# A change to a kernel

A Trainium2 kernel in Tile. Each change is traced through the code before it is run; then its result is given, and at the end why.

## The inputs

From the reference program:

~~~python
D_MODEL = 1024
BATCH = 1
SEQ = 512
DEPTH = 2
HEAD_DIM = 64
GMLP_WIDTH = D_MODEL // 4
GMLP_GROUPS = GMLP_WIDTH // HEAD_DIM
GMLP_CHUNK = 128
DSA_WIDTH = 3 * D_MODEL // 8
DSA_HEADS = DSA_WIDTH // HEAD_DIM
DSA_PATTERNS = ((128, 1), (512, 4), (2048, 16))
DSA_BLOCK = 64
GDN_WIDTH = D_MODEL - GMLP_WIDTH - DSA_WIDTH
GDN_HEADS = GDN_WIDTH // HEAD_DIM
GDN_CONV = 5
GDN_CHUNK = 64
ROT_DIM = HEAD_DIM // 4
ROPE_THETA = 500000.0
N_EXPERTS = 16
D_EXPERT = D_MODEL
EC_CAPACITY = 2
PLE_DIM = 256
NORM_EPS = 1e-6
MASK_VALUE = -1e30
IN_SPLITS = (GMLP_WIDTH, GMLP_WIDTH, DSA_WIDTH, DSA_WIDTH, DSA_WIDTH,
             3 * GDN_WIDTH, GDN_WIDTH, 2 * GDN_HEADS, 2 * GDN_HEADS)
IN_WIDTH = sum(IN_SPLITS)
MIX_WIDTH = GMLP_WIDTH + DSA_WIDTH + GDN_WIDTH
kernel_name = 'hybrid_bidir_encoder_block'
F32 = jnp.float32
~~~

The reference program's inputs, by name, type and shape:

~~~text
x: float32 [1, 512, 1024]
p: float32 [2, 1, 512, 256]
positions: int32 [1, 512]
g_mix: float32 [2, 1024]
w_in: float32 [2, 1024, 3224]
ln_v_g: float32 [2, 4, 64]
ln_v_b: float32 [2, 4, 64]
w_s: float32 [2, 4, 128, 128]
b_s: float32 [2, 4, 128]
q_norm_g: float32 [2, 64]
k_norm_g: float32 [2, 64]
conv_w: float32 [2, 5, 1152]
a_log: float32 [2, 2, 6]
dt_bias: float32 [2, 2, 6]
o_norm_g: float32 [2, 64]
w_out: float32 [2, 1024, 1024]
g_ffn: float32 [2, 1024]
w_router: float32 [2, 1024, 16]
w_e_gate: float32 [2, 16, 1024, 1024]
w_e_up: float32 [2, 16, 1024, 1024]
w_e_down: float32 [2, 16, 1024, 1024]
w_ple: float32 [2, 256, 1024]
g_ple: float32 [2, 1024]
g_ple_gate: float32 [2, 1024]
w_ple_gate: float32 [2, 1024, 1024]
~~~

## The kernel

This version passes the check below. Parts that the changes do not touch are left out, as marked.

~~~python
import math
from collections import deque
from contextlib import ExitStack
from itertools import chain
import numpy as np
import concourse.bass as bass
import concourse.tile as tile
from concourse import mybir
F32 = mybir.dt.float32
F32R = mybir.dt.float32r
I32 = mybir.dt.int32
AF = mybir.ActivationFunctionType
ALU = mybir.AluOpType
AX = mybir.AxisListType
PSUM = bass.MemoryType.PSUM
DRAM = bass.MemoryType.DRAM
D = 1024
S = 512
DEPTH = 2
NT = S // 128
KD = D // 128
HD = 64
GH = 6
AH = 6
NE = 16
CAP = 64
C = 32
NCH = S // C
EPS = 1e-6
THETA = 500000.0
C_AU, C_BQ, C_CQ, C_GATE, C_A = 0, 512, 1664, 2816, 3200
SLOTS = 12
P1 = 4
OWED = 0.5
INIT = 3
FILLS = (1.9, 1.5, 1.1)
QKV_BLOCKS = ((4, 5), (2, 3), (0, 1), (6, 7), (8,))
WO_COLS = ((0, 384), (384, 384), (768, 256))
def shape_constants():
    r = np.arange(128)
    same = (r[:, None] // C) == (r[None, :] // C)
    loc = r % C
    b = np.arange(C)
    parts = {}
    parts["ident"] = np.eye(128)
    parts["iota"] = np.broadcast_to(np.arange(1, CAP + 1)[None, :], (128, CAP))
    parts["mgt"] = same & (r[:, None] > r[None, :])
    parts["mlt"] = same & (r[:, None] < r[None, :])
    parts["cmask"] = np.stack([loc[:, None] <= b[None, :], loc[:, None] >= b[None, :]], 1)
    parts["negm"] = np.stack([np.where(b[None, :] >= loc[:, None], 0.0, -30000.0),
                              np.where(b[None, :] <= loc[:, None], 0.0, -30000.0)], 1)
    lane = np.arange(64)
    eg = np.zeros((128, 2, 2, 2, 64))
    ci = np.zeros((128, 4, 64))
    for half in range(2):
        for par in range(2):
            inc = (r // C) == (2 * half + par)
            eg[:, half, 0, par] = inc[:, None] & (loc[:, None] <= lane[None, :] % C)
            eg[:, half, 1, par] = inc[:, None] & (loc[:, None] >= lane[None, :] % C)
    for c in range(4):
        ci[:, c] = ((r // C) == c)[:, None]
    parts["egm"] = eg
    parts["cim"] = ci
    parts["bones"] = np.stack([r < 64, r >= 64], 1)
    parts["invf"] = np.broadcast_to(
        (np.float32(THETA) ** (-np.arange(8, dtype=np.float32) * np.float32(2.0) / np.float32(16)))[None, :], (128, 8))
    parts["upto"] = r[:, None] <= r[None, :]
    parts["ones"] = np.ones((128, 128))
    off, cols = {}, []
    o = 0
    for k, v in parts.items():
        v = np.asarray(v, np.float32).reshape(128, -1)
        off[k] = (o, v.shape[1])
        cols.append(v)
        o += v.shape[1]
    d = np.abs(r[:, None] - (np.arange(S + 384)[None, :] - 384))
    cnt = (d <= 64).astype(np.int64) + ((d % 4 == 0) & (d <= 256)) + (d % 16 == 0)
    am = np.where(cnt > 0, np.log(np.maximum(cnt, 1)), -1e30).astype(np.float32)
    return np.ascontiguousarray(np.concatenate(cols, 1)), off, am
CONST, COFF, AMASK = shape_constants()
CROUTE = CONST.shape[1] - 256
CKEEP = 128 + CAP
PP = {"conv": (0, 45), "b_s": (45, 4), "qk_g": (49, 2), "g_ffn": (51, 8), "g_pg": (59, 8)}
PPW = 67
PR = {"ln_g": (0, 256), "ln_b": (256, 256), "q_g": (512, 64), "k_g": (576, 64), "o_g": (640, 64),
      "a_log": (704, 12), "dt": (716, 12), "g_ple": (728, 1024), "g_mix": (1752, 1024)}
PRW = 2776
def rr_(ap):
    return ap.bitcast(F32R)
class K:
    def __init__(self, ctx, tc, A, out, dbg=None, layers=DEPTH, stop=None):
        self.ctx, self.tc, self.nc, self.A, self.out = ctx, tc, tc.nc, A, out
        self.dbg = dbg or {}
        self.layers = layers
        self.stop = stop
        self.halves = None
        self.cp = ctx.enter_context(tc.tile_pool(name="const", bufs=1))
        self.ps = ctx.enter_context(tc.tile_pool(name="ps", bufs=1, space=PSUM))
    def mark(self, label):
        pass
    def tap(self, name, ap):
        if name in self.dbg:
            self.nc.sync.dma_start(self.dbg[name], ap)
    def pb(self, shape, name, dtype=F32):
        return self.ps.tile(shape, dtype, tag="b", name=name, bufs=2)
    def pc(self, shape, name, dtype=F32):
        return self.ps.tile(shape, dtype, tag="c", name=name, bufs=2)
    def pg(self, shape, name, dtype=F32):
        return self.ps.tile(shape, dtype, tag="g", name=name, bufs=4)
    def slot(self, name):
        return self.cp.tile([128, 2048], F32, tag="slot", name=name, bufs=SLOTS)
    def gslot(self, name):
        return self.cp.tile([128, 2048], F32, tag="gslot", name=name, bufs=2)
    def half(self, name):
        if self.halves is None:
            tv = self.slot(name)
            self.halves = tv[:, 1024:]
            r = tv[:, 0:1024]
        else:
            r, self.halves = self.halves, None
        return r.rearrange("p (k n) -> p k n", k=4)
    def small(self, shape, name, bufs=1):
        return self.sm.tile(shape, F32, tag="s_" + name, name=name, bufs=bufs)
    def cst(self, name):
        o, n = COFF[name]
        return self.const[:, o:o + n] if o < CKEEP else self.mconst[:, o - CKEEP:o - CKEEP + n]
    def ppar(self, l, name):
        o, n = PP[name]
        return self.pp[:, l, o:o + n]
    def row(self, dst, l, name):
        o, n = PR[name]
        self.nc.scalar.dma_start(dst, self.A["pr"][l:l + 1, o:o + n].to_broadcast([128, n]))
    def rsqrt(self, y, ss, n, scale, eps):
        v = self.nc.vector
        w = (self.cp if n <= 4 else self.sm).tile([128, 3, n], F32, tag=f"nr{4 if n <= 4 else 48}", name="nr", bufs=2)
        hx, x, t = w[:, 0], w[:, 1], w[:, 2]
        v.tensor_scalar(x, ss, scale, eps, op0=ALU.mult, op1=ALU.add)
# ... lines 138 to 140 left out
        for _ in range(3):
# ... lines 142 to 145 left out
    def rsqrt1(self, y, ss, scale, eps):
        v = self.nc.vector
        w = self.cp.tile([128, 3], F32, tag="nr1", name="nr1", bufs=2)
        hx, x, t = (w[:, i:i + 1] for i in range(3))
        v.tensor_scalar(x, ss, scale, eps, op0=ALU.mult, op1=ALU.add)
        v.tensor_scalar(t.bitcast(I32), x.bitcast(I32), 1, None, op0=ALU.arith_shift_right)
        v.tensor_scalar(y.bitcast(I32), t.bitcast(I32), -1, 0x5F3759DF, op0=ALU.mult, op1=ALU.add)
        v.tensor_scalar(hx, ss, -0.5 * scale, -0.5 * eps, op0=ALU.mult, op1=ALU.add)
        for _ in range(3):
            v.tensor_scalar(t, y, y, hx, op0=ALU.mult, op1=ALU.mult)
            v.tensor_scalar(y, t, 1.5, y, op0=ALU.add, op1=ALU.mult)
    def setup(self):
        nc, cp, A = self.nc, self.cp, self.A
        self.const = cp.tile([128, CKEEP], F32, name="cst")
        self.ident = self.cst("ident")
        self.xsrc = A["x"].rearrange("b (t p) d -> p (b t) d", p=128)
        self.new_x()
        self.load_x([0])
        nc.scalar.dma_start(self.const, A["cst"][:, 0:CKEEP])
        self.pp = cp.tile([128, DEPTH, PPW], F32, name="pp")
        self.sin = cp.tile([128, NT, 8], F32, name="sin")
        self.cos = cp.tile([128, NT, 8], F32, name="cos")
    def setup2(self, l):
        nc, A = self.nc, self.A
        if l == 0:
            nc.scalar.dma_start(self.pp, A["pp"])
        self.mconst = self.one([128, CROUTE - CKEEP], "mcst")
        nc.scalar.dma_start(self.mconst, A["cst"][:, CKEEP:CROUTE])
        self.amask = self.one([128, S + 384], "amask")
    def new_x(self):
        self.xt = [self.slot("x").rearrange("p (t d) -> p t d", t=2) for _ in range(2)]
    def load_x(self, tiles):
        for t in tiles:
            self.nc.sync.dma_start(self.x(t), self.xsrc[:, t, :])
    def x(self, t):
        return self.xt[t // 2][:, t % 2, :]
    def trig(self):
        nc = self.nc
        v = nc.vector
        pi = self.cp.tile([128, NT], I32, name="pos_i")
# ... lines 186 to 208 left out
    def norm(self, t, gain, h):
        nc = self.nc
        ss = self.cp.tile([128, 1], F32, tag="nss", name="nss", bufs=2)
        rs = self.cp.tile([128, 1], F32, tag="nrs", name="nrs", bufs=2)
        nc.scalar.activation(h, self.x(t), AF.Square, accum_out=ss)
        self.rsqrt1(rs, ss, 1.0 / D, EPS)
        nc.vector.scalar_tensor_tensor(h, self.x(t), rs, gain, op0=ALU.mult, op1=ALU.mult)
    def split(self, hi, lo, src, scale=1.0):
        self.nc.scalar.activation(rr_(hi), src, AF.Copy, scale=scale)
        if scale == 1.0:
            self.nc.vector.tensor_tensor(rr_(lo), src, hi, op=ALU.subtract)
        else:
            self.nc.vector.scalar_tensor_tensor(rr_(lo), src, scale, hi, op0=ALU.mult, op1=ALU.subtract)
    def norm_T(self, t, h, hi, lo):
        ts = slice(t * 128, (t + 1) * 128)
        for half in range(2):
            p = self.pc([128, 4, 128], "nt")
            for k in range(4):
                kk = half * 4 + k
                self.nc.tensor.transpose(p[:, k, :], h[:, kk * 128:(kk + 1) * 128], self.ident)
            self.split(hi[half][:, :, ts], lo[half][:, :, ts], p)
    def wtile(self, src, cols, nk=KD):
        tv = self.slot("w")[:, :nk * cols].rearrange("p (k n) -> p k n", k=nk)
        self.nc.sync.dma_start(tv, src.rearrange("(k p) n -> p k n", p=128))
        return tv
    def wplan(self, specs):
        self.wq, self.wraw = list(specs), []
        self.wload()
    def wload(self, small=False):
        if self.wq:
            src, cols, nk = self.wq.pop(0)
            if small:
                kp = nk // 4
                raw = [self.t(1 + i % 2, [128, kp, cols], "wraw") for i in range(4)]
                for i in range(4):
                    self.nc.sync.dma_start(raw[i], src[i * kp * 128:(i + 1) * kp * 128, :]
                                           .rearrange("(k p) n -> p k n", p=128))
                self.wraw.append((raw, cols, nk))
            else:
                self.wraw.append(([self.wtile(src, cols, nk)], cols, nk))
    def wnext(self, ahead=True, small=False, gain=None, pieces=1, dve=0):
        raw, cols, nk = self.wraw.pop(0)
        n = nk * cols
# ... lines 252 to 271 left out
        return rr_(hi), rr_(lo)
    def mm3(self, p, lh, ll, rh, rl, first, last):
        pe = self.nc.tensor
        pe.matmul(p, lh, rh, start=first, stop=False)
        pe.matmul(p, lh, rl, start=False, stop=False)
        pe.matmul(p, ll, rh, start=False, stop=last)
    def proj_tok(self, w, t, name):
        cols = sum(hi.shape[2] for hi, _ in w)
        p = self.pb([128, cols], name)
        o = 0
        for hi, lo in w:
            n = hi.shape[2]
            self.proj_cols(p[:, o:o + n], (hi, lo), t, range(KD))
            o += n
        return p
    def proj_cols(self, p, w, t, ks, k0=0):
        ts = slice(t * 128, (t + 1) * 128)
        for k in ks:
            self.mm3(p, rr_(self.xh[k // 4][:, k % 4, ts]), rr_(self.xl[k // 4][:, k % 4, ts]),
                     w[0][:, k - k0, :], w[1][:, k - k0, :], k == 0, k == KD - 1)
    def mixer(self, l):
        nc, tc, A = self.nc, self.tc, self.A
        with tc.tile_pool(name=f"mix{l}", bufs=1, reuse_waits="tile") as mp:
            self.mp = self.sm = mp
            self.t = lambda i, shape, name: mp.tile(shape, F32, tag=f"t{i}", name=name, bufs=2)
            self.p1 = lambda shape, name: mp.tile(shape, F32, tag="p1", name=name, bufs=P1)
            self.p2 = lambda shape, name: mp.tile(shape, F32, tag="p2", name=name, bufs=2)
            self.one = lambda shape, name: mp.tile(shape, F32, tag=name, name=name, bufs=1)
            for tag, n, bufs in (("qk", 1024, 2), ("amask", S + 384, 1), ("wsT", 512, 1), ("mcst", CROUTE - CKEEP, 1),
                                 ("p1", 512, P1), ("p2", 512, 2)):
                for _ in range(bufs):
                    mp.tile([128, n], F32, tag=tag, name="place", bufs=bufs)
            self.mark("norm")
            g = self.gslot("grow")[:, :D]
            self.row(g, l, "g_mix")
            win, wo = A["w_in"][l], A["w_out"][l]
            specs = [(win[:, c:c + n], n, KD) for c, n in
                     [(C_AU, 256), (C_AU + 256, 256)]]
            specs += [(win[512 * i:512 * i + 512, C_GATE:C_GATE + 408], 408, 4) for i in range(2)]
# ... lines 311 to 353 left out
        def piece(gen):
            nonlocal last
            with ExitStack() as st:
                if last is not None:
                    st.enter_context(self.tc.issue_after(last))
                r = next(gen, None)
            ins = self.nc.cur_bb.bb.instructions
            k = len(ins) - 1
            while ins[k] is not last and ins[k].engine != self.nc.tensor.engine:
                k -= 1
            last = ins[k]
            return r
# ... lines 366 to 368 left out
        for _ in range(INIT):
# ... lines 370 to 380 left out
    def attn_qk(self, l, wq):
        self.mark("attn_qk")
        nc, mp = self.nc, self.mp
        v, act, pe, pool_e = nc.vector, nc.scalar, nc.tensor, nc.gpsimd
        at = [self.slot("att") for _ in range(3)]
        qT = self.qT = [a[:, 0:S] for a in at]
        kT = self.kT = [a[:, S:2 * S] for a in at]
        self.vat = [a[:, 2 * S:3 * S].rearrange("p (t n) -> p t n", t=NT) for a in at]
        g2 = self.small([128, 2, 64], "g2")
        o = PR["q_g"][0]
        nc.scalar.dma_start(g2, self.A["pr"][l:l + 1, o:o + 128].to_broadcast([128, 128]))
        pool_e.tensor_scalar(g2[:, 0, :], g2[:, 0, :], 0.125, None, op0=ALU.mult)
        rot = self.small([128, 2, 4, NT, 8], "rot")
        for s in range(2):
            for i, (tab, c) in enumerate(((self.cos, 0), (self.sin, 8), (self.cos, 8), (self.sin, 0))):
                pool_e.tensor_tensor(rot[:, s, i], tab, g2[:, s, None, c:c + 8].to_broadcast([128, NT, 8]), op=ALU.mult)
        gT = self.small([128, 2], "gT")
        pool_e.tensor_scalar(gT[:, 0:1], self.ppar(l, "qk_g")[:, 0:1], 0.125, None, op0=ALU.mult)
        pool_e.tensor_copy(gT[:, 1:2], self.ppar(l, "qk_g")[:, 1:2])
# ... lines 400 to 402 left out
        def second(i, t, qk):
            pt = self.pc([128, 2, 128], "qkTp")
            for j in range(2):
                pe.transpose(pt[:, j, :], qk[:, t, 2 * j:2 * j + 2, :].rearrange("p h d -> p (h d)"), self.ident)
            ts = slice(t * 128, (t + 1) * 128)
            for j in range(2):
                b = 2 * i + j
                if b < 3:
                    act.activation(qT[b][:, ts], pt[:, j], AF.Copy, scale=gT[:, 0:1])
                else:
                    act.activation(kT[b - 3][:, ts], pt[:, j], AF.Copy, scale=gT[:, 1:2])
        def first(i, w):
            w = [w]
            qk = mp.tile([128, NT, 4, 64], F32, tag="qk", name="qk", bufs=2)
            ss = self.small([128, NT, 4], "ssq", 2)
            ra = self.small([128, NT, 4], "ra", 2)
            for t in range(NT):
                p = self.proj_tok(w, t, "qkp")
                act.activation(qk[:, t].rearrange("p h d -> p (h d)"), p, AF.Copy)
                sq = self.p1([128, 4, 64], "sqa")
                for h in range(4):
                    act.activation(sq[:, h], qk[:, t, h], AF.Square, accum_out=ss[:, t, h:h + 1])
                if late:
                    second(*late.pop(0))
            f = lambda a: a.rearrange("p t h -> p (t h)")
            self.rsqrt(f(ra), f(ss), 16, 1.0 / 64, EPS)
            for t in range(NT):
                pool_e.tensor_tensor(qk[:, t], qk[:, t], ra[:, t, :, None].to_broadcast([128, 4, 64]), op=ALU.mult)
            ro = self.p2([128, 4, NT, 4, 8], "ro")
            x1, x2 = qk[:, :, :, 0:8], qk[:, :, :, 8:16]
            for a, b, s in (((0, 4, 0),), ((0, 2, 0), (2, 4, 1)), ((0, 4, 1),))[i]:
                for k, x in enumerate((x1, x2, x2, x1)):
                    v.tensor_tensor(ro[:, k, :, a:b], x[:, :, a:b],
                                    rot[:, s, k, :, None, :].to_broadcast([128, NT, b - a, 8]), op=ALU.mult)
            v.tensor_tensor(x1, ro[:, 0], ro[:, 1], op=ALU.subtract)
            v.tensor_tensor(x2, ro[:, 2], ro[:, 3], op=ALU.add)
            late.extend((i, t, qk) for t in range(NT))
        self.wload(small=True)
# ... lines 441 to 445 left out
        nc, A = self.nc, self.A
        v, act, pe, pool_e = nc.vector, nc.scalar, nc.tensor, nc.gpsimd
# ... lines 448 to 497 left out
    def attn_v(self, l, wv):
        self.mark("attn_v")
        for t in range(NT):
            p = self.pb([128, 384], "vp")
            for i in range(2):
                self.mark("attn_v")
                for k in (4 * i, 4 * i + 2):
                    self.proj_cols(p, wv[i], t, range(k, k + 2), 4 * i)
                    yield 1.0
                self.qk_rest()
            for j in range(3):
                self.nc.scalar.activation(self.vat[j][:, t, :], p[:, 128 * j:128 * j + 128], AF.Copy)
    def core(self, l):
        nc, mp = self.nc, self.mp
        v, act, pe = nc.vector, nc.scalar, nc.tensor
        yb = [self.slot("yTb")[:, :3 * S].rearrange("p (j n) -> p j n", j=3) for _ in range(2)]
        self.yTb = yb
        PTs = {}
        def first(j, t):
            ps = [self.pb([128, S], "sc") for _ in range(2)]
            for half in range(2):
                cs = slice(half * S // 2, (half + 1) * S // 2)
                for hp, p in enumerate(ps):
                    hl = slice(64 * hp, 64 * hp + 64)
                    pe.matmul(p[:, cs], self.qT[j][hl, t * 128:(t + 1) * 128], self.kT[j][hl, cs], start=True, stop=True)
            return [softmax(p, t) for p in ps]
        def softmax(p, t):
            P = mp.tile([128, S], F32, tag="p1", name="P", bufs=P1)
            mx = self.small([128, 1], "mx", 4)
            sm_ = self.small([128, 1], "smx", 4)
            v.tensor_tensor_reduce(P, p, self.amask[:, 384 - 128 * t:384 - 128 * t + S], scale=1.0,
                                   scalar=-3e38, op0=ALU.add, op1=ALU.max, accum_out=mx)
            v.tensor_scalar(mx, mx, -1.0, None, op0=ALU.mult)
            act.activation(P, P, AF.Exp, bias=mx, accum_out=sm_)
            v.reciprocal(sm_, sm_)
            v.tensor_scalar(P, P, sm_, None, op0=ALU.mult)
            return P
        def second(j, t, hp, P):
            pt = self.pc([128, NT, 128], "ptp")
            for kt in range(NT):
                pe.transpose(pt[:, kt, :], P[:, kt * 128:(kt + 1) * 128], self.ident)
            PT = self.p2([128, NT, 128], "PT")
            act.activation(PT, pt, AF.Copy)
            PTs[j, t, hp] = PT
        def third(j, t):
            po = self.pc([128, 128], "po")
            for kt in range(NT):
                for hp in range(2):
                    pe.matmul(po[64 * hp:64 * hp + 64, :], self.vat[j][:, kt, hp * 64:hp * 64 + 64],
                              PTs[j, t, hp][:, kt, :], start=(kt == 0), stop=(kt == NT - 1))
            ts = slice(t * 128, (t + 1) * 128)
            self.split(yb[0][:, j, ts], yb[1][:, j, ts], po)
        units = [(j, t) for j in range(3) for t in range(NT)]
        Ps = {}
        for i in range(len(units) + 2):
            self.mark("core")
            if i < len(units):
                Ps[i] = first(*units[i])
                yield 1.1
            if 0 <= i - 2:
                self.mark("core")
                third(*units[i - 2])
                yield 0.9
            if 0 <= i - 1 < len(units):
                for hp in range(2):
                    self.mark("core")
                    second(*units[i - 1], hp, Ps[i - 1][hp])
                    yield 0.5
    def gate_decay(self, l):
        self.mark("gate")
        nc, A, mp = self.nc, self.A, self.mp
        v, act, pe, pool_e = nc.vector, nc.scalar, nc.tensor, nc.gpsimd
        og = self.small([128, 64], "og")
# ... lines 571 to 620 left out
        for half in range(2):
# ... lines 622 to 640 left out
    def gdn_qkv(self, l):
        nc, A, mp = self.nc, self.A, self.mp
        v, act, pe, pool_e = nc.vector, nc.scalar, nc.tensor, nc.gpsimd
        KQT = self.KQT = self.one([128, 3, NCH, 64], "KQT")
        conv = self.ppar(l, "conv").rearrange("p (b k) -> p b k", k=5)
        pss = self.pg([128, NT, 12], "pss")
        vtok = self.vtok = self.one([128, NT, 384], "vtok")
# ... lines 648 to 650 left out
        for blocks in QKV_BLOCKS:
            wts = ahead or self.wnext()
            for b in blocks:
# ... lines 654 to 674 left out
                if part < 2:
# ... lines 676 to 680 left out
                    act.activation(th, sl, AF.Square)
                def second(part=part, j=j, th=th, sl=sl):
                    if part < 2:
                        o = (6 if part == 0 else 0) + 2 * j
                        for t in range(NT):
                            pe.matmul(pss[:, t, o:o + 2], th[:, t * 128:(t + 1) * 128], bones, start=True, stop=True)
                    if part:
                        pt = self.pc([128, NT, 128], "tokp")
                        for t in range(NT):
                            pe.transpose(pt[:, t, :], sl[:, t * 128:(t + 1) * 128], self.ident)
                        dstt = ktok if part == 1 else vtok
                        act.activation(dstt[:, :, j * 128:(j + 1) * 128], pt, AF.Copy,
                                       scale=1.0 if part == 1 else 0.5)
# ... lines 694 to 707 left out
        v, pool_e = self.nc.vector, self.nc.gpsimd
        rk = self.rk = self.small([128, NT, 12], "rk")
        nk = self.nk = self.small([128, NT, 6], "nk")
# ... lines 711 to 725 left out
    def gdn_chunk(self, l):
        nc, mp = self.nc, self.mp
        v, act, pe, pool_e = nc.vector, nc.scalar, nc.tensor, nc.gpsimd
        KQT, g, rk = self.KQT, self.g, self.rk
        AT = self.AT = self.gslot("AT").rearrange("p (d m b) -> p d m b", d=2, m=32)
        pool_e.memset(AT[:, :, 24:32, :], 0.0)
        QKm = self.QKm = self.one([128, 2, 24, 32], "QKm")
        cm = self.cst("cmask").rearrange("p (d b) -> p d b", d=2)
        ng = self.cst("negm").rearrange("p (d b) -> p d b", d=2)
        for t in range(NT):
            self.mark("chunk")
            GC = self.t(1, [128, 2, 6, 32], "GC")
# ... lines 738 to 746 left out
            E = self.t(4, [128, 2, 6, 32], "E")
# ... lines 748 to 765 left out
    def gdn_inv(self, l):
        self.mark("inv")
        nc, mp = self.nc, self.mp
        v, act, pe, pool_e = nc.vector, nc.scalar, nc.tensor, nc.gpsimd
# ... lines 770 to 773 left out
        X = self.gslot("X").rearrange("p (c i j) -> p c i j", c=2, i=32)
# ... lines 775 to 779 left out
        for j in range(1, 31):
            n = 31 - j
            T = self.t(3, [128, 2, n, j], "T")
# ... lines 783 to 786 left out
    def gdn_inv_T(self, l):
        self.mark("invT")
        v, pe, br, X = self.nc.vector, self.nc.tensor, self.br, self.X
        XT = self.XT = self.gslot("XT").rearrange("p (d m b) -> p d m b", d=2, m=32)
        for dr in range(2):
            Xd = X[:, dr] if dr == 0 else X[:, dr].rearrange("p i j -> p j i")
            v.transpose(XT[:, dr].rearrange("p m t -> p t m"), Xd)
        v.tensor_tensor(XT[:, :, 0:24], XT[:, :, 0:24], br[:, :, 0:24, None].to_broadcast([128, 2, 24, 32]), op=ALU.mult)
    def gdn_scan(self, l):
        nc, mp = self.nc, self.mp
        v, act, pe, pool_e = nc.vector, nc.scalar, nc.tensor, nc.gpsimd
        KQT, XT, QKm, kdec, vtok, EG, DC = self.KQT, self.XT, self.QKm, self.kdec, self.vtok, self.EG, self.DC
# ... lines 799 to 872 left out
        nc, mp = self.nc, self.mp
# ... lines 874 to 915 left out
    def w_out_last(self, l):
        self.mark("w_out2")
        w = self.wo2
        for t in range(NT):
# ... lines 920 to 927 left out
            if "x_mix" in self.dbg:
                self.nc.sync.dma_start(self.dbg["x_mix"][:, t, :], self.x(t))
    def moe(self, l):
        nc, tc, A = self.nc, self.tc, self.A
        v, act, pe, pool_e = nc.vector, nc.scalar, nc.tensor, nc.gpsimd
        self.mark("router")
        ep = self.sm = self.ctx2.enter_context(tc.tile_pool(name=f"moe{l}", bufs=1, reuse_waits="tile"))
        for tag, kb, bufs in (("wx", 8, 3), ("hid", 4, 1), ("hidT", 4, 2), ("yl", 4, 1), ("sg", 4, 1), ("yh", 4, 1)):
            for _ in range(bufs):
                ep.tile([128, 256 * kb], F32, tag=tag, name="place", bufs=bufs)
        hh = ep.tile([128, NT, D], F32, tag="hh", name="hh")
        hl = ep.tile([128, NT, D], F32, tag="hl", name="hl")
        identr = ep.tile([128, 128], F32R, name="identr")
        pool_e.tensor_copy(identr, self.ident)
        wr = ep.tile([128, KD, NE], F32, name="wr")
        nc.scalar.dma_start(wr, A["w_router"][l].rearrange("(k p) n -> p k n", p=128))
        gT = self.ppar(l, "g_ffn")
        pool_e.tensor_tensor(wr, wr, gT[:, :, None].to_broadcast([128, KD, NE]), op=ALU.mult)
        xT = [self.slot("xT").rearrange("p (k n) -> p k n", k=4) for _ in range(2)]
        ss = ep.tile([128, NT], F32, name="ss")
        rs = ep.tile([128, NT], F32, name="rs")
        mc = ep.tile([128, 256], F32, tag="OT", name="mc", bufs=3)
        nc.scalar.dma_start(mc, A["cst"][:, CROUTE:])
        mcr = ep.tile([128, 256], F32R, tag="OT", name="mcr", bufs=3)
# ... lines 952 to 954 left out
        mx = ep.tile([128, NT], F32, name="rmx")
        sm_ = ep.tile([128, NT], F32, name="rsm")
        aff_ = ep.tile([128, NT, 32], F32, name="aff")
# ... lines 958 to 986 left out
        wk = ep.tile([64, S // 2], F32, tag="OT", name="topk", bufs=3)
        top = ep.tile([64, CAP], F32, name="top")
# ... lines 989 to 993 left out
        rev = ep.tile([32, CAP], F32, name="rev")
        thr = ep.tile([32, 1], F32, name="thr")
        v.tensor_copy(rev, top[32:64, ::-1])
        v.tensor_tensor(rev, rev, top[0:32], op=ALU.max)
        v.tensor_reduce(thr, rev, axis=AX.X, op=ALU.min)
# ... lines 999 to 1001 left out
        ge = ep.tile([128, 2, NT, NE], F32, name="ge")
        for i, op in enumerate((ALU.is_gt, ALU.is_equal)):
            v.tensor_tensor(rr_(ge[:, i]), aff, pth[:, None, 0:NE].to_broadcast([128, NT, NE]), op=op)
        above = ep.tile([128, 3, NE], F32, name="above")
# ... lines 1006 to 1014 left out
        rank = ep.tile([128, NT, NE], F32, name="rank")
        slots = ep.tile([128, 2, NT, NE], F32, tag="OT", name="slots", bufs=3)
        v.tensor_tensor(slots, ge, pr, op=ALU.mult)
        v.tensor_tensor(rank, slots[:, 0], slots[:, 1], op=ALU.add)
        self.tap("rank", rank)
        affr = ep.tile([128, NT, NE, 2], F32, name="affr")
        rsr = ep.tile([128, NT, 2], F32, name="rsr")
        def ple_e():
# ... lines 1023 to 1029 left out
            es = ep.tile([128, NT, 2], F32, name="es")
            er = ep.tile([128, NT], F32, name="er")
# ... lines 1032 to 1041 left out
            esc = ep.tile([128, NT], F32, name="esc")
# ... lines 1043 to 1048 left out
        self.xe, self.OT, self.gsl = {}, {}, {}
        def gather(qd):
            self.mark("gather")
            OH = ep.tile([128, NT, 4, CAP], F32, tag="OH", name="OH", bufs=1)
# ... lines 1053 to 1055 left out
            OHf = rr_(OH.rearrange("p t e s -> p t (e s)"))
            xe = self.gslot("xe").rearrange("p (k n) -> p k n", k=KD)
            for pi in (0, 1):
                self.xe[2 * qd + pi] = xe[:, :, 128 * pi:128 * pi + 128]
            for kp in range(4):
                self.mark("gather")
                for kk in (2 * kp, 2 * kp + 1):
                    p = self.pb([128, 4 * CAP], "xep")
                    ks = slice(kk * 128, (kk + 1) * 128)
                    for t in range(NT):
                        pe.matmul(p, rr_(hh[:, t, ks]), OHf[:, t, :], start=(t == 0), stop=False)
                        pe.matmul(p, rr_(hl[:, t, ks]), OHf[:, t, :], start=False, stop=(t == NT - 1))
                    act.activation(xe[:, kk, :], p, AF.Copy, scale=gT[:, kk:kk + 1])
                yield
            self.mark("gather")
            if qd == 0:
# ... lines 1072 to 1075 left out
            for pi in (2 * qd, 2 * qd + 1):
# ... lines 1077 to 1080 left out
                OT = ep.tile([128, NT, 128], F32, tag="OT", name="OT", bufs=3)
# ... lines 1082 to 1090 left out
                gsl = ep.tile([128, 4], F32, tag="gsl", name="gsl", bufs=4)
                v.tensor_reduce(gsl[0:64, 0:1], pgs[0:64, 0:2], axis=AX.X, op=ALU.add)
                v.tensor_reduce(gsl[64:128, 0:1], pgs[64:128, 2:4], axis=AX.X, op=ALU.add)
                v.tensor_reduce(gsl[:, 3:4], pgs[:, 4:6], axis=AX.X, op=ALU.add)
                v.tensor_scalar(gsl[:, 1:2], gsl[:, 3:4], 0.5, None, op0=ALU.mult)
                v.tensor_tensor(gsl[:, 2:3], gsl[:, 1:2], gsl[:, 3:4], op=ALU.mult)
                self.OT[pi], self.gsl[pi] = OT, gsl
        ring = deque(["wx"] * 3 + [(("hid", 1), ("hidT", 2)), (("hidT", 2), ("yl", 1)), (("sg", 1), ("yh", 1)), "gslot"]
                     + ["slot"] * SLOTS)
        def taken(n, back=False):
            for _ in range(n):
                ring.remove("slot")
                if back:
                    ring.append("slot")
        def etile(src):
            tag = ring.popleft()
            if tag in ("slot", "wx"):
                ring.append(tag)
            if isinstance(tag, tuple):
                tv = [ep.tile([128, D], F32, tag=name, name="wy", bufs=bufs) for name, bufs in tag]
                for k in range(2):
                    nc.sync.dma_start(tv[k], src[128 * k:128 * k + 128, :])
                return tv
            if tag == "slot":
                tv = self.wtile(src, D, nk=2)
            else:
                tv = (self.gslot("wz") if tag == "gslot" else
                      ep.tile([128, 2 * D], F32, tag="wx", name="wx", bufs=3)).rearrange("p (k n) -> p k n", k=2)
                nc.sync.dma_start(tv, src.rearrange("(k p) n -> p k n", p=128))
            return [tv[:, k, :] for k in range(2)]
        def gemm(ws, lhs, pt):
            for q in range(4):
                self.mark("experts")
                wt = [etile(ws[ei][q * 256:(q + 1) * 256, :]) for ei in range(2)]
                for k in range(2):
                    kk = q * 2 + k
                    for nh in range(2):
                        for ei in range(2):
                            pe.matmul(pt[nh][64 * ei:64 * ei + 64, :], lhs[:, kk, 64 * ei:64 * ei + 64],
                                      wt[ei][k][:, nh * 512:nh * 512 + 512],
                                      start=(kk == 0), stop=(kk == KD - 1))
                yield
        def run(gen):
            for _ in gen:
                pass
        def scatter(pi, yh, yl):
            self.mark("scatter")
            OT = self.OT.pop(pi)
# ... lines 1139 to 1153 left out
        for pi in range(NE // 2):
# ... lines 1155 to 1171 left out
            sg = ep.tile([128, 1024], F32, tag="sg", name="sg", bufs=1)
# ... lines 1173 to 1178 left out
            hid = ep.tile([128, 1024], F32, tag="hid", name="hid", bufs=1)
            hidT = ep.tile([128, KD, 128], F32, tag="hidT", name="hidT", bufs=2)
# ... lines 1181 to 1187 left out
            if pi == 5:
                for part in (hh, hl):
                    for t in range(NT):
                        pool_e.tensor_tensor(self.x(t), self.x(t), part[:, t, :], op=ALU.add)
            self.mark("experts")
            for nh in range(2):
                p = self.pc([128, 4, 128], "htp")
                for k in range(4):
                    kk = nh * 4 + k
                    pe.transpose(p[:, k, :], hid[:, kk * 128:(kk + 1) * 128], self.ident)
                act.activation(hidT[:, nh * 4:nh * 4 + 4, :], p, AF.Copy)
            if pi == NE // 2 - 1:
                break
            pY = [self.pg([128, 512], "pY") for _ in range(2)]
            run(gemm([A["w_e_down"][l, i] for i in es_], hidT, pY))
            yh = ep.tile([128, 1024], F32, tag="yh", name="yh", bufs=1)
            yl = ep.tile([128, 1024], F32, tag="yl", name="yl", bufs=1)
# ... lines 1205 to 1216 left out
        th_ = ep.tile([128, KD, S], F32, tag="hh", name="gTh")
        tl_ = ep.tile([128, KD, S], F32, tag="hl", name="gTl")
        sq2 = ep.tile([128, NT, 4], F32, name="sq2")
        OT = self.OT.pop(pi)
        yh = ep.tile([128, 1024], F32, tag="yh", name="yh", bufs=1)
        yl = ep.tile([128, 1024], F32, tag="yl", name="yl", bufs=1)
        for c in range(4):
            self.mark("experts")
            cs = slice(256 * c, 256 * c + 256)
            pY = self.pg([128, 256], "pY")
            for half in range(2):
                rows = slice(512 * half, 512 * half + 512)
                wt = []
                for ei in range(2):
                    w = self.half("wd")
                    nc.sync.dma_start(w, A["w_e_down"][l, es_[ei]][rows, cs].rearrange("(k p) n -> p k n", p=128))
                    wt.append(w)
                for k in range(4):
                    for ei in range(2):
                        pe.matmul(pY[64 * ei:64 * ei + 64, :], hidT[:, 4 * half + k, 64 * ei:64 * ei + 64],
                                  wt[ei][:, k, :], start=(half + k == 0), stop=(half * k == 3))
            act.activation(rr_(yh[:, cs]), pY, AF.Copy, scale=gsl[:, 0:1])
            v.scalar_tensor_tensor(rr_(yl[:, cs]), pY, gsl[:, 0:1], yh[:, cs], op0=ALU.mult, op1=ALU.subtract)
            self.mark("scatter")
            for t in range(NT):
# ... lines 1242 to 1246 left out
                junk = ep.tile([128, 256], F32, tag="hid", name="junk", bufs=1)
# ... lines 1248 to 1259 left out
        ssum = ep.tile([128, NT], F32, name="ssum")
        v.tensor_reduce(ssum, sq2, axis=AX.X, op=ALU.add)
        rg = ep.tile([128, NT], F32, name="rg")
# ... lines 1263 to 1266 left out
        for c in range(4):
# ... lines 1268 to 1270 left out
            for t0 in range(0, NT, n):
# ... lines 1272 to 1277 left out
                for t in range(t0, t0 + n):
                    th = ep.tile([128, 256], F32, tag="OT", name="th5", bufs=3)
# ... lines 1280 to 1292 left out
    def run(self):
        dp = self.ctx.enter_context(self.tc.tile_pool(name="scratch", bufs=1, space=DRAM))
        self.scratch = dp.tile([128, NT, D], F32, name="scratch")
        self.setup()
        for l in range(self.layers):
            self.mixer(l)
            if self.stop == "mixer":
                break
            with ExitStack() as self.ctx2:
                self.moe(l)
def layout(inp):
    f = {k: np.asarray(a) for k, a in inp.items()}
    L = DEPTH
    pp = np.concatenate([
        f["conv_w"].reshape(L, 5, 9, 128).transpose(3, 0, 2, 1).reshape(128, L, 45),
        f["b_s"].transpose(2, 0, 1),
        np.tile(np.stack([f["q_norm_g"], f["k_norm_g"]], 2), (1, 2, 1)).transpose(1, 0, 2),
        f["g_ffn"].reshape(L, 8, 128).transpose(2, 0, 1),
        f["g_ple_gate"].reshape(L, 8, 128).transpose(2, 0, 1)], axis=2)
    pr = np.concatenate([
        f["ln_v_g"].reshape(L, 256), f["ln_v_b"].reshape(L, 256), f["q_norm_g"], f["k_norm_g"], f["o_norm_g"],
        f["a_log"].reshape(L, 12), f["dt_bias"].reshape(L, 12), f["g_ple"], f["g_mix"]], axis=1)
    arrays = {
        "x": f["x"], "positions": f["positions"],
# ... lines 1317 to 1325 left out
def kernel(**inputs):
    import concourse.bacc as bacc
    from concourse.bass_utils import run_bass_kernel_spmd
    arrays = layout(inputs)
    nc = bacc.Bacc("TRN2", target_bir_lowering=False, num_devices=1, dynamic_dma_scratch_size=256)
    A = {k: nc.dram_tensor(f"in_{k}_dram", a.shape, mybir.dt.from_np(a.dtype), kind="ExternalInput").ap()
         for k, a in arrays.items()}
    out = nc.dram_tensor("out_0_dram", (1, S, D), F32, kind="ExternalOutput").ap()
    with tile.TileContext(nc, schedule_with_timeline_sim=True) as tc, ExitStack() as ctx:
        K(ctx, tc, A, out).run()
    r = run_bass_kernel_spmd(nc, [{f"in_{k}_dram": a for k, a in arrays.items()}], core_ids=[0])
    return r.results[0]["out_0_dram"]
~~~

## The check

Each version is built for the chip and then run in the instruction-level simulator with its race detector on. The run must end, and the outputs must be finite and agree with the reference within bounds. A version can fail by a data race, a semaphore race, a deadlock, NaN or inf, wrong values, a read of memory that it has not written, or a refusal by the build. The simulator fills memory that was never written with NaN and refuses most reads of bytes that still belong to an earlier tile. Tile gives a tile its slot at its first write; tiles of one tag take their slots in the order in which the code first writes them, while other ready work may be reordered; a deadlock over slots is found when the kernel is built.

## Change 1, to the kernel above

~~~diff
--- before.py
+++ after.py
@@ -30,7 +30,7 @@
 THETA = 500000.0
 C_AU, C_BQ, C_CQ, C_GATE, C_A = 0, 512, 1664, 2816, 3200
 SLOTS = 12
-P1 = 4
+WX = 5
 OWED = 0.5
 INIT = 3
 FILLS = (1.9, 1.5, 1.1)
@@ -80,11 +80,14 @@
 CONST, COFF, AMASK = shape_constants()
 CROUTE = CONST.shape[1] - 256
 CKEEP = 128 + CAP
-PP = {"conv": (0, 45), "b_s": (45, 4), "qk_g": (49, 2), "g_ffn": (51, 8), "g_pg": (59, 8)}
-PPW = 67
+PP = {"conv": (0, 45), "b_s": (45, 4), "qk_g": (49, 2), "g_ffn": (51, 8), "g_pg": (59, 8), "g_exp": (67, 8)}
+PPW = 75
 PR = {"ln_g": (0, 256), "ln_b": (256, 256), "q_g": (512, 64), "k_g": (576, 64), "o_g": (640, 64),
       "a_log": (704, 12), "dt": (716, 12), "g_ple": (728, 1024), "g_mix": (1752, 1024)}
 PRW = 2776
+def every(n, kk):
+    o = 128 * n * (kk // n) + kk % n
+    return slice(o, o + 127 * n + 1, n)
 def rr_(ap):
     return ap.bitcast(F32R)
 class K:
@@ -294,11 +297,12 @@
         with tc.tile_pool(name=f"mix{l}", bufs=1, reuse_waits="tile") as mp:
             self.mp = self.sm = mp
             self.t = lambda i, shape, name: mp.tile(shape, F32, tag=f"t{i}", name=name, bufs=2)
-            self.p1 = lambda shape, name: mp.tile(shape, F32, tag="p1", name=name, bufs=P1)
+            self.p1 = lambda shape, name: mp.tile(shape, F32, tag="p1", name=name, bufs=3)
             self.p2 = lambda shape, name: mp.tile(shape, F32, tag="p2", name=name, bufs=2)
             self.one = lambda shape, name: mp.tile(shape, F32, tag=name, name=name, bufs=1)
             for tag, n, bufs in (("qk", 1024, 2), ("amask", S + 384, 1), ("wsT", 512, 1), ("mcst", CROUTE - CKEEP, 1),
-                                 ("p1", 512, P1), ("p2", 512, 2)):
+                                 ("p1", 512, 3), ("p2", 512, 2), ("KQT", 3 * NCH * 64, 1), ("kdec0", NT * 384, 1),
+                                 ("kdec1", NT * 384, 1), ("vtok", NT * 384, 1), ("QKm", 48 * 32, 1)):
                 for _ in range(bufs):
                     mp.tile([128, n], F32, tag=tag, name="place", bufs=bufs)
             self.mark("norm")
@@ -383,9 +387,12 @@
         nc, mp = self.nc, self.mp
         v, act, pe, pool_e = nc.vector, nc.scalar, nc.tensor, nc.gpsimd
         at = [self.slot("att") for _ in range(3)]
-        qT = self.qT = [a[:, 0:S] for a in at]
-        kT = self.kT = [a[:, S:2 * S] for a in at]
-        self.vat = [a[:, 2 * S:3 * S].rearrange("p (t n) -> p t n", t=NT) for a in at]
+        qT = self.qT = [a[:, 0:2 * S].rearrange("p (e n) -> p e n", e=2) for a in at]
+        kT = self.kT = [a[:, 2 * S:3 * S] for a in at]
+        self.vat = [a[:, 3 * S:].rearrange("p (t n) -> p t n", t=NT) for a in at]
+        for q in qT:
+            pool_e.memset(q[64:128, 0, :], 0.0)
+            pool_e.memset(q[0:64, 1, :], 0.0)
         g2 = self.small([128, 2, 64], "g2")
         o = PR["q_g"][0]
         nc.scalar.dma_start(g2, self.A["pr"][l:l + 1, o:o + 128].to_broadcast([128, 128]))
@@ -408,7 +415,8 @@
             for j in range(2):
                 b = 2 * i + j
                 if b < 3:
-                    act.activation(qT[b][:, ts], pt[:, j], AF.Copy, scale=gT[:, 0:1])
+                    act.activation(qT[b][0:64, 0, ts], pt[0:64, j], AF.Copy, scale=gT[0:64, 0:1])
+                    act.activation(qT[b][64:128, 1, ts], pt[64:128, j], AF.Copy, scale=gT[64:128, 0:1])
                 else:
                     act.activation(kT[b - 3][:, ts], pt[:, j], AF.Copy, scale=gT[:, 1:2])
         def first(i, w):
@@ -508,23 +516,17 @@
             for j in range(3):
                 self.nc.scalar.activation(self.vat[j][:, t, :], p[:, 128 * j:128 * j + 128], AF.Copy)
     def core(self, l):
-        nc, mp = self.nc, self.mp
+        nc = self.nc
         v, act, pe = nc.vector, nc.scalar, nc.tensor
         yb = [self.slot("yTb")[:, :3 * S].rearrange("p (j n) -> p j n", j=3) for _ in range(2)]
         self.yTb = yb
         PTs = {}
-        def first(j, t):
-            ps = [self.pb([128, S], "sc") for _ in range(2)]
-            for half in range(2):
-                cs = slice(half * S // 2, (half + 1) * S // 2)
-                for hp, p in enumerate(ps):
-                    hl = slice(64 * hp, 64 * hp + 64)
-                    pe.matmul(p[:, cs], self.qT[j][hl, t * 128:(t + 1) * 128], self.kT[j][hl, cs], start=True, stop=True)
-            return [softmax(p, t) for p in ps]
-        def softmax(p, t):
-            P = mp.tile([128, S], F32, tag="p1", name="P", bufs=P1)
-            mx = self.small([128, 1], "mx", 4)
-            sm_ = self.small([128, 1], "smx", 4)
+        def first(j, t, hp):
+            p = self.pb([128, S], "sc")
+            pe.matmul(p, self.qT[j][:, hp, t * 128:(t + 1) * 128], self.kT[j], start=True, stop=True)
+            P = self.p1([128, S], "P")
+            mx = self.small([128, 1], "mx", 3)
+            sm_ = self.small([128, 1], "smx", 3)
             v.tensor_tensor_reduce(P, p, self.amask[:, 384 - 128 * t:384 - 128 * t + S], scale=1.0,
                                    scalar=-3e38, op0=ALU.add, op1=ALU.max, accum_out=mx)
             v.tensor_scalar(mx, mx, -1.0, None, op0=ALU.mult)
@@ -547,22 +549,21 @@
                               PTs[j, t, hp][:, kt, :], start=(kt == 0), stop=(kt == NT - 1))
             ts = slice(t * 128, (t + 1) * 128)
             self.split(yb[0][:, j, ts], yb[1][:, j, ts], po)
-        units = [(j, t) for j in range(3) for t in range(NT)]
+        units = [(j, t, hp) for j in range(3) for t in range(NT) for hp in range(2)]
         Ps = {}
-        for i in range(len(units) + 2):
+        for i in range(len(units) + 3):
             self.mark("core")
             if i < len(units):
                 Ps[i] = first(*units[i])
-                yield 1.1
-            if 0 <= i - 2:
+                yield 0.9
+            if 0 <= i - 2 < len(units):
                 self.mark("core")
-                third(*units[i - 2])
+                second(*units[i - 2], Ps.pop(i - 2))
+                yield 0.5
+            if i - 3 >= 0 and units[i - 3][2]:
+                self.mark("core")
+                third(*units[i - 3][:2])
                 yield 0.9
-            if 0 <= i - 1 < len(units):
-                for hp in range(2):
-                    self.mark("core")
-                    second(*units[i - 1], hp, Ps[i - 1][hp])
-                    yield 0.5
     def gate_decay(self, l):
         self.mark("gate")
         nc, A, mp = self.nc, self.A, self.mp
@@ -932,16 +933,16 @@
         v, act, pe, pool_e = nc.vector, nc.scalar, nc.tensor, nc.gpsimd
         self.mark("router")
         ep = self.sm = self.ctx2.enter_context(tc.tile_pool(name=f"moe{l}", bufs=1, reuse_waits="tile"))
-        for tag, kb, bufs in (("wx", 8, 3), ("hid", 4, 1), ("hidT", 4, 2), ("yl", 4, 1), ("sg", 4, 1), ("yh", 4, 1)):
+        for tag, kb, bufs in (("wx", 8, WX), ("hid", 4, 1), ("hidT", 4, 2), ("yl", 4, 1), ("sg", 4, 1), ("yh", 4, 1)):
             for _ in range(bufs):
                 ep.tile([128, 256 * kb], F32, tag=tag, name="place", bufs=bufs)
         hh = ep.tile([128, NT, D], F32, tag="hh", name="hh")
         hl = ep.tile([128, NT, D], F32, tag="hl", name="hl")
         identr = ep.tile([128, 128], F32R, name="identr")
         pool_e.tensor_copy(identr, self.ident)
-        wr = ep.tile([128, KD, NE], F32, name="wr")
+        wr = ep.tile([128, KD, NE], F32, tag="OT", name="wr", bufs=3)
         nc.scalar.dma_start(wr, A["w_router"][l].rearrange("(k p) n -> p k n", p=128))
-        gT = self.ppar(l, "g_ffn")
+        gT, gE = self.ppar(l, "g_ffn"), self.ppar(l, "g_exp")
         pool_e.tensor_tensor(wr, wr, gT[:, :, None].to_broadcast([128, KD, NE]), op=ALU.mult)
         xT = [self.slot("xT").rearrange("p (k n) -> p k n", k=4) for _ in range(2)]
         ss = ep.tile([128, NT], F32, name="ss")
@@ -1061,11 +1062,11 @@
                 self.mark("gather")
                 for kk in (2 * kp, 2 * kp + 1):
                     p = self.pb([128, 4 * CAP], "xep")
-                    ks = slice(kk * 128, (kk + 1) * 128)
+                    ks = every(2, kk)
                     for t in range(NT):
                         pe.matmul(p, rr_(hh[:, t, ks]), OHf[:, t, :], start=(t == 0), stop=False)
                         pe.matmul(p, rr_(hl[:, t, ks]), OHf[:, t, :], start=False, stop=(t == NT - 1))
-                    act.activation(xe[:, kk, :], p, AF.Copy, scale=gT[:, kk:kk + 1])
+                    act.activation(xe[:, kk, :], p, AF.Copy, scale=gE[:, kk:kk + 1])
                 yield
             self.mark("gather")
             if qd == 0:
@@ -1095,7 +1096,7 @@
                 v.tensor_scalar(gsl[:, 1:2], gsl[:, 3:4], 0.5, None, op0=ALU.mult)
                 v.tensor_tensor(gsl[:, 2:3], gsl[:, 1:2], gsl[:, 3:4], op=ALU.mult)
                 self.OT[pi], self.gsl[pi] = OT, gsl
-        ring = deque(["wx"] * 3 + [(("hid", 1), ("hidT", 2)), (("hidT", 2), ("yl", 1)), (("sg", 1), ("yh", 1)), "gslot"]
+        ring = deque(["wx"] * WX + [(("hid", 1), ("hidT", 2)), (("hidT", 2), ("yl", 1)), (("sg", 1), ("yh", 1)), "gslot"]
                      + ["slot"] * SLOTS)
         def taken(n, back=False):
             for _ in range(n):
@@ -1103,20 +1104,18 @@
                 if back:
                     ring.append("slot")
         def etile(src):
+            src = src.rearrange("(p k) n -> p k n", k=2)
             tag = ring.popleft()
             if tag in ("slot", "wx"):
                 ring.append(tag)
             if isinstance(tag, tuple):
                 tv = [ep.tile([128, D], F32, tag=name, name="wy", bufs=bufs) for name, bufs in tag]
                 for k in range(2):
-                    nc.sync.dma_start(tv[k], src[128 * k:128 * k + 128, :])
+                    nc.sync.dma_start(tv[k], src[:, k, :])
                 return tv
-            if tag == "slot":
-                tv = self.wtile(src, D, nk=2)
-            else:
-                tv = (self.gslot("wz") if tag == "gslot" else
-                      ep.tile([128, 2 * D], F32, tag="wx", name="wx", bufs=3)).rearrange("p (k n) -> p k n", k=2)
-                nc.sync.dma_start(tv, src.rearrange("(k p) n -> p k n", p=128))
+            tv = (self.slot("w") if tag == "slot" else self.gslot("wz") if tag == "gslot" else
+                  ep.tile([128, 2 * D], F32, tag="wx", name="wx", bufs=WX)).rearrange("p (k n) -> p k n", k=2)
+            nc.sync.dma_start(tv, src)
             return [tv[:, k, :] for k in range(2)]
         def gemm(ws, lhs, pt):
             for q in range(4):
@@ -1194,7 +1193,7 @@
                 p = self.pc([128, 4, 128], "htp")
                 for k in range(4):
                     kk = nh * 4 + k
-                    pe.transpose(p[:, k, :], hid[:, kk * 128:(kk + 1) * 128], self.ident)
+                    pe.transpose(p[:, k, :], hid[:, every(2 if pi < NE // 2 - 1 else 4, kk)], self.ident)
                 act.activation(hidT[:, nh * 4:nh * 4 + 4, :], p, AF.Copy)
             if pi == NE // 2 - 1:
                 break
@@ -1229,7 +1228,7 @@
                 wt = []
                 for ei in range(2):
                     w = self.half("wd")
-                    nc.sync.dma_start(w, A["w_e_down"][l, es_[ei]][rows, cs].rearrange("(k p) n -> p k n", p=128))
+                    nc.sync.dma_start(w, A["w_e_down"][l, es_[ei]][rows, cs].rearrange("(p k) n -> p k n", k=4))
                     wt.append(w)
                 for k in range(4):
                     for ei in range(2):
@@ -1308,7 +1307,8 @@
         f["b_s"].transpose(2, 0, 1),
         np.tile(np.stack([f["q_norm_g"], f["k_norm_g"]], 2), (1, 2, 1)).transpose(1, 0, 2),
         f["g_ffn"].reshape(L, 8, 128).transpose(2, 0, 1),
-        f["g_ple_gate"].reshape(L, 8, 128).transpose(2, 0, 1)], axis=2)
+        f["g_ple_gate"].reshape(L, 8, 128).transpose(2, 0, 1),
+        f["g_ffn"].reshape(L, 4, 128, 2).transpose(2, 0, 1, 3).reshape(128, L, 8)], axis=2)
     pr = np.concatenate([
         f["ln_v_g"].reshape(L, 256), f["ln_v_b"].reshape(L, 256), f["q_norm_g"], f["k_norm_g"], f["o_norm_g"],
         f["a_log"].reshape(L, 12), f["dt_bias"].reshape(L, 12), f["g_ple"], f["g_mix"]], axis=1)
~~~

### Trace

1. The hunks in order:
   - `P1 = 4` goes and `WX = 5` arrives.
   - `PP` gains `g_exp` at 67, so `PPW` is 75. A helper `every` is added.
   - Tag `p1` drops to 3 buffers. Placeholders for `KQT`, `kdec0`, `kdec1`, `vtok` and `QKm` are added.
   - `att` slots are split anew, with a two-plane zero-padded `qT` and Pool memsets. The q evacuation becomes two activations.
   - `core` works per head, with one 512-column score matmul and a new loop order.
   - In `moe`, `wx` has 5 buffers, `wr` moves to tag `OT`, and the gather columns, expert weight rows and `hid` columns are permuted.
   - `layout` appends the permuted `g_ffn`.

2. Do the parameter widths agree? 45+4+2+8+8+8 = 75, and the tile is `[128, DEPTH, PPW]`. The new array is `reshape(L, 4, 128, 2).transpose(2, 0, 1, 3).reshape(128, L, 8)`, so entry [p, l, 2q+k] is g_ffn[256q+2p+k]. It is concatenated last, after `g_ple_gate` at 59..66, hence at 67. It is loaded by the `setup2` DMA at l = 0, before any `moe`.

3. `att` layout: a slot has 2048 columns. `qT` takes 0:1024 as two planes of 512, `kT` 1024:1536, `vat` 1536:2048 as 4×128. Nothing overlaps. Is every `qT` byte written? Plane 0 has rows 0..63 from `qT[b][0:64, 0, ts]` and rows 64..127 from the memset; plane 1 is the mirror. b runs 0,1,2 and ts runs four blocks of 128, so all 512 columns are covered. Pool touches only SBUF here. The scale operands start on the same partitions as their data.

4. The memsets make the `att` tiles first written at the top of `attn_qk`, earlier than before. Could this use up the 12 slots? All three are held together with weights in `attn_v` anyway. The slot sequence in `wnext`, `interleave` and the mixer body is partly left out, so the early peak cannot be totalled. This remains open, with no printed fault.

5. Score matmul: stationary `qT[j][:, hp, t*128:...]` is [128,128] and moving `kT[j]` is [128,512]. The output is 512 fp32, exactly one 2 KiB bank, the limit the Trainium skill gives in its PSUM page. The other head's k rows meet zeros. `kT` is filled for every row and column by b = 3..5, so no NaN is multiplied by zero. The result is the head's score.

6. `core` loop, 24 units, i = 0..26.
   - i=0: first(0). i=1: first(1). i=2: first(2), second(0). i=3: first(3), second(1). i=4: first(4), second(2), then third for units 0 and 1, since `units[1][2]` is 1.
   - i=13: first(13), second(11); units[10] has hp 0, so no third.
   - i=25: second(23). i=26: third for units[23].

   Every unit gets all its stages. `Ps.pop(i - 2)` always finds its key.

7. Tag `p1`, 3 buffers: after first(i), P(i-2), P(i-1) and P(i) live. second(i-2) then frees one before first(i+1) asks for it. Full but satisfiable. The old loop held 4 of 4 after `first`, so a fill piece taking `p1` at that yield faces the same fullness. Any other `p1` user in the left-out lines cannot be weighed.

8. Tag `p2`, 2 buffers: at i=4 second(2) wants a third PT while PT(0) and PT(1) await `third`, which is written after it. Is this a cycle? second(2)'s PE work is transposes into `ptp`, which do not need PT. Only its activation waits for PT(0). `third` needs PT(0), PT(1) and a `c` buffer. Of the two `c` buffers, ptp(2) holds one, and ptp(1) is free once PT(1) was copied. So `po` obtains a bank, the matmuls run, PT(0) is freed, and the copy of ptp(2) follows. No cycle without a fill.

9. With a fill between the yield of 0.5 and `third`: suppose the fill takes the other `c` buffer. Its evacuation, an activation, is written after the blocked PT(2) copy. If ACT had to follow code order, `po` would find both `c` buffers held and the build would deadlock. But first writes of one tag keep code order, while other ready work may be reordered. An evacuation that writes another tag is ready and may be placed ahead. `piece` pins only the PE order through `issue_after(last)` on a tensor instruction. The cycle is not forced.

   A fill using `p2` here would also be dangerous. The old loop left both PTs live across a yield as well, and the gdn bodies are partly left out.

10. `mx` and `smx` have 3 buffers. Each is last read inside the same `first` (`v.tensor_scalar(P, P, sm_, ...)`), so 3 suffices. `core` no longer defines `mp`, and its printed uses are gone: P uses `self.p1` and PT uses `self.p2`.

11. Placeholders: KQT 3·16·64, vtok 4·384 and QKm 48·32 = 2·24·32 match the printed tiles. The `kdec` tags are made in left-out lines. Removal of `P1` is matched on every printed use.

12. `every(2, kk)`: kk=0 gives 0:255:2; kk=3 gives 257:512:2; kk=7 gives 769:1024:2. Each has 128 elements within 1024. The gather puts column 256q+2p+k on partition p of `xe[:, 2q+k]`, and `gE` scales by the same index. `etile` now loads row 2p+k of the 256-row block. The contraction matches: `kk = q * 2 + k`.

13. `hid` transposes: for pi<7 `every(2, kk)` matches the down weights through `etile`. For pi=7 `every(4, kk)` gives 512·(kk//4)+kk%4+4p, end 1024 at kk=7. The `wd` DMA gives 512·half+4p+k and `hidT[:, 4 * half + k]` is used. They agree. The strided operands step only within dim 1, so partitions are untouched.

14. Ring: the pops for pi=0 are now five `wx`, then the three pairs at pops 5, 6, 7, then `gslot` at 8. The first gemm makes 8 pops, so all pairs are written before `sg`, `hid`, `yl` and `yh` proper. `gslot` moves from pop 6 to pop 8, the first pop of the second gemm. If gather(1) took its `xe` before that, `wz` would wait for `xe` of quad 0, which pi=1 still reads: a deadlock. Where gather(1) starts lies in left-out lines, so this remains open.

15. Tag `OT`: wr, mc, mcr, then wk, slots. `wr` is last needed for router logits and `mc` is copied to `mcr`. wk takes a freed slot and slots another. No printed cycle.

16. Space in `moe`, in bytes:
    - const pool: 98304+16384+768+600+256, plus about 350 small, ≈ 116660.
    - moe: wx 40960, the placed set 24576, hh and hl 32768, OT 6144, OH 4096, identr 512, other small about 3040, ≈ 112100.

    The total is about 228760 against 229376, less the 256 of scratch if that is per partition. It fits by a few hundred bytes, and `wr` leaving its own 512 makes the room. Small left-out tiles could matter.

17. Weighing: the index maps agree on both sides and each pipeline drains. The riskiest new access is the third PT of `second` before `third`; it closes because `third` needs only `po` and older PTs. The remaining risks are a build refusal for space and a slot deadlock through left-out lines. The forecast is that the check is passed.

Verdict before the run: it passes the check (chance of passing: 77 in 100).

### Result

The version passed the check.

## Why change 1 passed

A near version deadlocked:

~~~text
DeadlockException: Deadlock detected!
Tile PT_2760 (needed by I-2761, InstActivation from kernel.py::544) is waiting for a slot of tag 't1' of pool 'mix0' (bufs=2); all of that tag's slots are held by PT_2644, tm_2749.
Tile po_2769 (needed by I-2770, InstMatmult from kernel.py::550) is waiting for a slot of tag 'c' of pool 'ps' (bufs=2); all of that tag's slots are held by ptp_2755, ptp_2762.
Tile PT_2767 (needed by I-2768, InstActivation from kernel.py::544) is waiting for a slot of tag 't2' of pool 'mix0' (bufs=2); all of that tag's slots are held by PT_2667, rr_2752.
[cut]
~~~

From that version to this one (the hunks that bear on the fault; 5 others are left out):

~~~diff
--- before.py
+++ after.py
@@ -541,5 +539,5 @@
             for kt in range(NT):
                 pe.transpose(pt[:, kt, :], P[:, kt * 128:(kt + 1) * 128], self.ident)
-            PT = self.t(1 + hp, [128, NT, 128], "PT")
+            PT = self.p2([128, NT, 128], "PT")
             act.activation(PT, pt, AF.Copy)
             PTs[j, t, hp] = PT
@@ -552,19 +550,18 @@
             ts = slice(t * 128, (t + 1) * 128)
             self.split(yb[0][:, j, ts], yb[1][:, j, ts], po)
-        units = [(j, t) for j in range(3) for t in range(NT)]
+        units = [(j, t, hp) for j in range(3) for t in range(NT) for hp in range(2)]
         Ps = {}
-        for i in range(len(units) + 2):
+        for i in range(len(units) + 3):
             self.mark("core")
             if i < len(units):
                 Ps[i] = first(*units[i])
-                yield 1.1
-            if 0 <= i - 1 < len(units):
-                for hp in range(2):
-                    self.mark("core")
-                    second(*units[i - 1], hp, Ps[i - 1][hp])
-                    yield 0.5
-            if 0 <= i - 2:
+                yield 0.9
+            if 0 <= i - 2 < len(units):
                 self.mark("core")
-                third(*units[i - 2])
+                second(*units[i - 2], Ps.pop(i - 2))
+                yield 0.5
+            if i - 3 >= 0 and units[i - 3][2]:
+                self.mark("core")
+                third(*units[i - 3][:2])
                 yield 0.9
     def gate_decay(self, l):
~~~

Likeliest break: the PT/ptp handoff in `core`. At even i from 4 to 24, `second` asks for a third PT while `p2` (2 buffers) holds the two that `third` must read. The new order keeps it safe: only one `second` per trip, then `if i - 3 >= 0 and units[i - 3][2]:` runs `third`. Only one `ptp` is stuck, its partner having been copied, so `po` can take the other `c` buffer, `third` runs and frees both PTs.

The near version ran `second` for both heads, then `third`. Its PTs used `self.t(1 + hp, ...)`, two buffers per tag, shared with `tm_2749` and `rr_2752`. The message shows the cycle: PT_2760 and PT_2767 wait for slots held by PT_2644 and PT_2667 plus those two; both `c` buffers are held by ptp_2755 and ptp_2762; `po_2769`, the output of the `third` that reads the old PTs, waits for `c`. Why `tm` and `rr` stay held is in unprinted lines.

The earlier passing kernel ran `third` before the `second` pair, with PT in `p2`. Rule, from message and code: a consumer must get its buffer without waiting on tiles that only it can free. Moving PT to `p2` without the reorder would likely still block both `ptp` (not run).

On a chip. No chip run of this version is shown, and a pass in the simulator leaves that open.

The trace in hindsight. Step 8 decided it: one blocked `ptp` leaves a `c` buffer for `po`; step 9 rightly probed a fill taking that buffer. Recounts agree: 24 units, 27 trips; 3 `p1` tiles live; 8 pops per `gemm`, so `gslot` is pop 8; `every(2, 7)` ends at 1024; the listed `moe` tiles sum to 109056 bytes before the small ones. Steps 4, 9, 14 and 15 rested partly on left-out lines (slot order, fill bodies, start of gather(1), the uses of `wr` and `mc`), and step 16 on an estimate of small tiles. The pass settles those doubts for this build: slots suffice, space suffices, no fill closes the cycle.

To carry over. When a pipelined loop is reordered or a tile moves to another tag, count, for each tag, the buffers held by producers that are blocked when the consumer first asks for its own, fill work at the yields included.
